# A change to a kernel

A Trainium2 kernel in raw Bass for eight cores. Each change is traced through the code before it is run; then its result is given, and at the end why.

## The inputs

From the reference program:

~~~python
D_MODEL = 1024
BATCH = 4
SEQ = 4096
DEPTH = 1
GRID_W = 64
HEAD_DIM = 64
D_ATTN = D_MODEL // 2
N_Q_HEADS = D_ATTN // HEAD_DIM
N_KV_HEADS = 2
Q_PER_KV = N_Q_HEADS // N_KV_HEADS
D_KV = N_KV_HEADS * HEAD_DIM
Q_BLOCK = 128
ROPE_THETA = 10000.0
AXIS_DIM = HEAD_DIM // 2
N_FREQ = AXIS_DIM // 2
D_LRU = D_MODEL // 2
LRU_BLOCKS = 8
LRU_BLOCK_W = D_LRU // LRU_BLOCKS
LRU_C = 8.0
CONV_W = 4
CONV_PAD = (2, 1)
N_DIR = 2
D_MIX = D_ATTN + D_LRU
D_IN = D_ATTN + 2 * D_KV + 2 * D_LRU
D_FF = 4 * D_MODEL
D_PLE = 256
NORM_EPS = 1e-6
def setup_inputs(seed: int = 0) -> dict:
    key = jax.random.key(seed)
    ks = jax.random.split(key, 24)
    f32 = jnp.float32
    nrm = lambda k, shape, s: jax.random.normal(k, shape, f32) * s
    gain = lambda k, shape: 1.0 + 0.02 * jax.random.normal(k, shape, f32)
    u = jax.random.uniform(ks[12], (DEPTH, N_DIR, D_LRU), f32, 0.9, 0.999)
    a0 = u ** (1.0 / LRU_C)
    lam = jnp.log(a0) - jnp.log1p(-a0)
    return {
        "x": nrm(ks[0], (BATCH, SEQ, D_MODEL), 1.0),
        "p": nrm(ks[1], (DEPTH, BATCH, SEQ, D_PLE), 1.0),
        "mix_norm": gain(ks[2], (DEPTH, D_MODEL)),
        "w_in": nrm(ks[3], (DEPTH, D_MODEL, D_IN), D_MODEL ** -0.5),
        "q_norm": gain(ks[4], (DEPTH, HEAD_DIM)),
        "k_norm": gain(ks[5], (DEPTH, HEAD_DIM)),
        "conv_w": nrm(ks[6], (DEPTH, CONV_W, D_LRU), CONV_W ** -0.5),
        "conv_b": nrm(ks[7], (DEPTH, D_LRU), 0.01),
        "lru_wa": nrm(ks[8], (DEPTH, N_DIR, LRU_BLOCKS, LRU_BLOCK_W, LRU_BLOCK_W), LRU_BLOCK_W ** -0.5),
        "lru_ba": nrm(ks[9], (DEPTH, N_DIR, D_LRU), 0.01),
        "lru_wx": nrm(ks[10], (DEPTH, N_DIR, LRU_BLOCKS, LRU_BLOCK_W, LRU_BLOCK_W), LRU_BLOCK_W ** -0.5),
        "lru_bx": nrm(ks[11], (DEPTH, N_DIR, D_LRU), 0.01),
        "lru_lambda": lam,
        "attn_out_norm": gain(ks[13], (DEPTH, D_ATTN)),
        "lru_out_norm": gain(ks[14], (DEPTH, D_LRU)),
        "w_out": nrm(ks[15], (DEPTH, D_MIX, D_MODEL), D_MIX ** -0.5),
        "mlp_norm": gain(ks[16], (DEPTH, D_MODEL)),
        "w_up": nrm(ks[17], (DEPTH, D_MODEL, D_FF), D_MODEL ** -0.5),
        "w_down": nrm(ks[18], (DEPTH, D_FF, D_MODEL), D_FF ** -0.5),
        "ple_norm": gain(ks[19], (DEPTH, D_MODEL)),
        "w_ple_gate": nrm(ks[20], (DEPTH, D_MODEL, D_MODEL), D_MODEL ** -0.5),
        "w_ple_proj": nrm(ks[21], (DEPTH, D_PLE, D_MODEL), D_PLE ** -0.5),
        "final_norm": gain(ks[22], (D_MODEL,)),
    }
~~~

## The kernel

This version passes the check below. Parts that the changes do not touch are left out, as marked.

~~~python
import numpy as np
import concourse.bass as bass
import concourse.mybir as mybir
from concourse.bass_utils import run_bass_kernel_spmd
F32 = mybir.dt.float32
BF16 = mybir.dt.bfloat16
ALU = mybir.AluOpType
AF = mybir.ActivationFunctionType
AX = mybir.AxisListType
D = 1024
S_FULL = 4096
TOK = 2048
D_IN = 1792
D_FF = 4096
EPS = 1e-6
N_CORES = 8
SCALE = 64 ** -0.5
TABLES = {"ln": "natural_log_exp_and_others", "tanh": "exp_and_others", "gelu": "gelu_and_others", "sqrt": "sqrt_and_others"}
P_MIX, P_MLP, P_PLE, P_CONV, P_CONVB, P_LBA, P_LBX, P_LAM, P_AG, P_LG, P_FG = 0, 8, 16, 24, 44, 48, 56, 64, 72, 76, 80
M_NB, M_TMP, M_THI, M_TLO, M_HBA, M_HBX, M_HCL = 16, 17, 24, 44, 64, 72, 80
class T:
    def __init__(self, nc, name, ncols, dt, at):
        self.ap = nc.alloc_sbuf_tensor_at(name, [128, ncols], dt, offset=at)[:, :]
        self.pstep = self.ap.ap[0][0]
        self.ncols = ncols
    def v(self, off, dims, p0=0, np_=128):
        return bass.AP(self.ap.tensor, self.ap.offset + p0 * self.pstep + off,
                       [[self.pstep, np_]] + [list(d) for d in dims])
    def c(self, lo, hi, p0=0, np_=128):
        return self.v(lo, [[1, hi - lo]], p0, np_)
    def full(self):
        return self.c(0, self.ncols)
    def rev(self, off, n):
        return self.v(off + n - 1, [[-1, n]])
class Place:
    def __init__(self, nc, at, end):
        self.nc, self.at, self.end = nc, at, end
    def take(self, name, ncols, dt):
        t = T(self.nc, name, ncols, dt, self.at)
        self.at += (ncols * (4 if dt == F32 else 2) + 63) // 64 * 64
        assert self.at <= self.end, (name, self.at, self.end)
        return t
class Count:
    def __init__(self, sem):
        self.sem, self.n = sem, 0
    def on(self, inst):
        inst.then_inc(self.sem, 1)
        self.n += 1
        return self.n
NIT = 512
GATES = [(cc_, 1, 3 - j_) if j_ < 4 else (cc_, 0, j_ - 4) for cc_ in range(4) for j_ in range(6)]
CONV_OF = [4 * cc_ + j_ if j_ < 4 else 4 * cc_ + 7 - j_ for cc_ in range(4) for j_ in range(6)]
N_SET = 6
ROOTS = 4
STEPS = [("conv", 0), ("conv", 1)]
for g_ in range(24):
    STEPS += [("gate", g_, 0), ("gate", g_, 1)]
    c_ = {0: 4 * (g_ // 6) + 3 if g_ >= 6 else 2, 1: 3 if g_ < 6 else None, 2: 4 * (g_ // 6) + 4, 3: 4 * (g_ // 6) + 5,
          5: 4 * (g_ // 6) + 6}.get(g_ % 6)
    if c_ is not None and c_ < 16:
        STEPS.append(("conv", c_))
STEP = {s_: k_ for k_, s_ in enumerate(STEPS)}
PAIR_OF = [(4, 0, 2, 6)[k_ % 4] for k_ in range(len(STEPS))]
def tail_units(tb):
    us = [("assq", tb), ("gap", 4.3)]
    us += [("out", tb, d) for d in range(8)]
    us += [("gap", 1.5)]
    us += [("up", tb, j) for j in range(4)] + [("hssq", tb, 0)] + [("up", tb, j) for j in range(4, 32)]
    us += [("down", tb, d, part) for d in range(8) for part in range(4)]
    us += [("gap", 3.0), ("hssq", tb, 1), ("pgate", tb, 0)]
    for d in range(1, 8):
        us += [("pgate", tb, d), ("proj", tb, d - 1)]
    us += [("proj", tb, 7), ("gap", 2.5), ("hssq", tb, 2)]
    return us
COST = {"lssq": 2.0, "assq": 0.86, "out": 1.72, "hssq": 1.72, "up": 1.72, "down": 1.72, "pgate": 1.72, "proj": 0.43}
def added(tb, k):
    return tb < 2 or (tb == 2 and k == 0)
def squares_until(tb, k):
    return sum(1 if added(t_, k) else 8 for t_ in range(tb + 1))
EMPTIES = {"lssq": "a", "assq": "a", "out": "d", "hssq": "a", "up": "a", "down": "d", "pgate": "d", "proj": "d", "qp": "d", "qt": "d"}
# ... lines 81 to 87 stand in the diff
    tot_, sum_ = sum(costs_), 0.0
    for u_, c_ in zip(us_, costs_):
# ... lines 90 to 98 stand in the diff
N_DOWN = sum(1 for u_ in REST if u_[0] == "down")
LAST = (REST[:4] + FOURTH[:1] + REST[4:N_DOWN] + FOURTH[1:5] + REST[N_DOWN:-1] + FOURTH[5:9] + REST[-1:] + FOURTH[9:])
BESIDE = {u_ for s_ in SLOTS for u_ in s_}
UNITS = [u_ for s_ in SLOTS for u_ in s_] + LAST
USE, EMPTIED, BANK, USE_BEFORE = {}, [], [], []
for i_, u_ in enumerate(UNITS):
    if u_[0] in EMPTIES:
        if u_[0] in ("down", "qp") and u_[-1]:
            USE[u_] = USE[u_[:-1] + (0,)]
            continue
        USE[u_] = k_ = len(EMPTIED)
        e_ = EMPTIES[u_[0]]
        EMPTIED.append((e_, 1 + sum(1 for x_, _ in EMPTIED if x_ == e_)))
        if i_ < len(UNITS) - len(LAST):
            BANK.append(6 + k_ % 2)
        else:
            BANK.append((6, 7, 0, 1, 2, 3)[k_ % 6])
        USE_BEFORE.append(max([j_ for j_ in range(k_) if BANK[j_] == BANK[k_]] + [-1]))
ROOT = {u_: i_ + 1 for i_, u_ in enumerate(u_ for u_ in UNITS if u_[0] in ("assq", "hssq"))}
def piece_of(u):
    at = {"out": 0, "up": 2, "down": 10, "pgate": 18}
    if u[0] not in at:
        return None
    return 20 * u[1] + at[u[0]] + (u[2] if u[0] == "down" else u[2] // 4)
PIECES = []
LAST_USE = {}
for u_ in UNITS:
    if piece_of(u_) is not None:
        if piece_of(u_) not in PIECES:
            PIECES.append(piece_of(u_))
        LAST_USE[piece_of(u_)] = USE[u_]
N_RING = 3
RING = {p_: (i_ % N_RING, i_ // N_RING + 1) for i_, p_ in enumerate(PIECES)}
def build_program():
    nc = bass.Bass("TRN2", target_bir_lowering=False)
    def din(name, shape):
        return nc.dram_tensor(name, list(shape), F32, kind="ExternalInput").ap()
    xT_d = din("xT", [D, S_FULL])
    pT_d = din("pT", [256, TOK])
    w_in = din("w_in", [D, D_IN])
    ropeC = din("ropeC", [S_FULL, 64])
    ropeS = din("ropeS", [S_FULL, 64])
    gqk = din("gqk", [1, 256])
    prm_d = din("prm", [128, 96])
    wbd_d = din("wbd", [16 * 128, 128])
    wst_d = din("wst", [20 * 128, 4096])
    w_proj = din("w_proj", [128, 2048])
    out_d = nc.dram_tensor("out", [D, TOK], F32, kind="ExternalOutput").ap()
    wqb_d = nc.dram_tensor("wqb", [128, 4096], BF16).ap()
    xb_d = nc.dram_tensor("xb", [3 * 128, 4096], BF16).ap()
    wbf_d = nc.dram_tensor("wbf", [20 * 128, 4096], BF16).ap()
    w_in_v = w_in.rearrange("(c p) n -> p c n", p=128)
    xT_v = xT_d.rearrange("(c p) n -> p c n", p=128)
    out_v = out_d.rearrange("(c p) n -> p c n", p=128)
    END = 229344
    K = Place(nc, 16512, END)
    identf = K.take("identf", 128, F32)
    identb = K.take("identb", 128, BF16)
    ones = K.take("ones", 128, BF16)
    onef = K.take("onef", 16, F32)
    prm = K.take("prm", 96, F32)
    gq = K.take("gq", 256, F32)
    misc = K.take("misc", 96, F32)
    thb = K.take("thb", 20, BF16)
    colQ = K.take("colQ", 16, F32)
    KT = [K.take(f"KT{i}", 512, BF16) for i in range(8)]
    VX = [K.take(f"VX{i}", 4 * 192, BF16) for i in range(8)]
    QT = [K.take(f"QT{i}", 4 * 512, BF16) for i in range(4)]
    WP = K.take("WP", 2048, BF16)
# ... lines 168 to 193 left out
    qnb = [A.take(f"qn{k}", 640, F32) for k in range(2)]
    t2b = [A.take(f"t2{k}", 640, F32) for k in range(2)]
    qrb = [A.take(f"qr{k}", 640, BF16) for k in range(2)] + [T(nc, "qr2", 640, BF16, dn_at)]
# ... lines 197 to 215 left out
    for i in range(N_SET):
# ... lines 217 to 219 left out
        LA.append(at_.take(f"la{i}", 1024, F32))
        LI.append(at_.take(f"li{i}", 1024, F32))
# ... lines 222 to 224 left out
    HB = C.take("HB", 2048, F32)
# ... lines 226 to 285 left out
    s_fp, s_fa, s_fd = sem("s_fp"), sem("s_fa"), sem("s_fd")
# ... lines 287 to 292 left out
    s_tq, s_sqq, s_ssf, s_srq, s_qnq, s_cpq, s_qrq = (sem("s_tq"), sem("s_sqq"), sem("s_ssf"), sem("s_srq"), sem("s_qnq"),
                                                      sem("s_cpq"), sem("s_qrq"))
# ... lines 295 to 308 left out
    with nc.Block() as block:
        @block.sync
        def _(e):
# ... lines 312 to 362 left out
            e.wait_ge(s_fp, USE["qt", 15] + 1)
            x_load(0)
            for n, w in enumerate(PIECES):
# ... lines 366 to 384 left out
        def _(e):
# ... lines 386 to 413 left out
            def rotate(t):
                blk, i, k = t // 4, t % 4, t % 2
                o, sl = with_q(blk), blk % 2
                sq_, qn, t2, qr = sqb[k], qnb[k], t2b[k], qrb[t % 3]
# ... lines 418 to 422 left out
                if o:
                    e.tensor_tensor(out=t2.v(0, [[256, 2], [32, 8], [1, 32]]), in0=qn.v(256, [[-256, 2], [32, 8], [1, 32]]),
                                    in1=GSq[sl].v(i * 64, [[32, 2], [0, 8], [1, 32]]), op=ALU.mult)
                q.on(e.tensor_tensor(out=t2.v(512, [[64, 2], [32, 2], [1, 32]]), in0=qn.v(576, [[-64, 2], [32, 2], [1, 32]]),
# ... lines 427 to 431 left out
                if o:
                    e.tensor_tensor(out=qr.v(0, [[32, 2], [64, 8], [1, 32]]), in0=sq_.v(0, [[256, 2], [32, 8], [1, 32]]),
                                    in1=t2.v(0, [[256, 2], [32, 8], [1, 32]]), op=ALU.add)
                e.tensor_tensor(out=qr.v(512, [[32, 2], [64, 2], [1, 32]]), in0=sq_.v(512, [[64, 2], [32, 2], [1, 32]]),
# ... lines 436 to 464 left out
            for k, s in enumerate(STEPS):
# ... lines 466 to 471 left out
            def lssq(tb):
                if tb == 0:
                    e.wait_ge(s_yg, 8)
                if tb >= 2:
                    e.wait_ge(s_fp, USE["lssq", tb - 2] + 1)
                for cc in range(4):
                    i_ = square(ylq[tb % 2].c(cc * 512, (cc + 1) * 512), YLF[cc].c(tb * 512, (tb + 1) * 512))
                i_.then_inc(s_ylq, 1)
            def qp(t, part):
                if part:
                    e.wait_ge(s_fd, EMPTIED[USE["qp", t, 0]][1])
                    square(sqf[t % 2].full(), qf[t % 2].full()).then_inc(s_sqq, 1)
            def qn(t):
                blk, i, k = t // 4, t % 4, t % 2
                e.wait_ge(s_tq, blk)
                e.wait_ge(s_qnq, t - 3)
                q.on(e.tensor_tensor(out=t2f[k].v(0, [[256, 2], [32, 8], [1, 32]]), in0=qnf[k].v(256, [[-256, 2], [32, 8], [1, 32]]),
                                     in1=tqS[blk - 1].v(i * 64, [[32, 2], [0, 8], [1, 32]]), op=ALU.mult))
                if t >= 7:
                    e.wait_ge(s_fp, USE["qt", t - 3] + 1)
                e.wait_ge(s_cpq, t - 3)
                e.wait_ge(q.sem, q.n)
                e.tensor_tensor(out=qrf[t % 3].v(0, [[32, 2], [64, 8], [1, 32]]), in0=sqf[k].v(0, [[256, 2], [32, 8], [1, 32]]),
                                in1=t2f[k].v(0, [[256, 2], [32, 8], [1, 32]]), op=ALU.add).then_inc(s_qrq, 1)
            def y_sq(u):
                if u >= 4:
                    e.wait_ge(s_fp, USE["assq", u // 4 - 1] + 1)
                e.wait_ge(s_y0, u + 1)
                square(ysq[u % 4].full(), y0[u % 4].full()).then_inc(s_ysq, 1)
            def h_sq(tb, d, k):
                if added(tb, k):
                    h_ = H[tb % 2].c(d * 512, (d + 1) * 512)
                    if d == 0:
                        q.on(square(sum_h.full(), h_))
                        return
                    q.on(square(sq_n[d % 2].full(), h_))
                    e.wait_ge(q.sem, q.n)
                    if d < 7:
                        q.on(e.tensor_tensor(out=sum_h.full(), in0=sum_h.full(), in1=sq_n[d % 2].full(), op=ALU.add))
                    else:
                        e.tensor_tensor(out=sum_b.full(), in0=sum_h.full(), in1=sq_n[d % 2].full(), op=ALU.add).then_inc(s_hs[k], 1)
                    return
                square(SQ_[tb].c(d * 512, (d + 1) * 512), H[tb % 2].c(d * 512, (d + 1) * 512)).then_inc(s_hs[k], 1)
            def out(tb, d):
                if d == 0:
                    if tb == 0:
                        e.wait_ge(s_yln, 16)
                    elif tb < 3:
                        e.wait_ge(s_fp, USE["hssq", tb - 1, 2] + 1)
                e.wait_ge(s_fd, EMPTIED[USE["out", tb, d]][1])
                h_sq(tb, d, 0)
            def up(tb, j):
                if j == 0:
                    if tb:
                        e.wait_ge(s_fp, USE["proj", tb - 1, 7] + 1)
                    e.dma_start(out=pb.v(0, [[512, 2], [1, 512]]),
                                in_=pT_d.rearrange("(c p) n -> p c n", p=128)[:, :, tb * 512:(tb + 1) * 512]).then_inc(d_pb, 16)
            def down(tb, d, part):
                if part == 3:
                    if d == 0:
                        e.wait_ge(s_fp, USE["hssq", tb, 0] + 1)
                    e.wait_ge(s_h2, 8 * tb + d + 1)
                    h_sq(tb, d, 1)
            def proj(tb, d):
                if d == 0:
                    e.wait_ge(s_fp, USE["hssq", tb, 1] + 1)
                e.wait_ge(s_h3, 8 * tb + d + 1)
                h_sq(tb, d, 2)
            def hssq(tb, k):
                if tb == 3 and k == 2:
                    e.wait_ge(s_r, ROOT["hssq", tb, 2])
# ... lines 543 to 549 stand in the diff
                for u in SLOTS[m] if m < PAIRS else []:
                    if u[0] in todo:
                        todo[u[0]](*u[1:])
            for u in LAST:
                if u[0] in todo:
                    todo[u[0]](*u[1:])
        @block.tensor
        def _(e):
            def mm(out, lhsT, rhs, start, stop):
                return e.matmul(out, lhsT=lhsT, rhs=rhs, start=start, stop=stop)
            def ssq(blk):
                e.wait_ge(s_sqx, blk + 1)
                if blk >= 5:
                    e.wait_ge(s_sqp, blk - 4)
                if blk:
                    e.wait_ge(s_col, blk)
                for c in range(8):
                    i_ = mm(PS(6, 0, [[1, 512]]), ones.full(), sqx.c(c * 512, (c + 1) * 512), c == 0, c == 7)
                i_.then_inc(s_ssq, 1)
            def cols(blk):
                e.wait_ge(s_l, blk + 1)
                for i in range(4):
                    i_ = mm(PS(6, i, [[1, 1]]), lb[blk % 2].c(i * 128, (i + 1) * 128, np_=1), onef.c(0, 1, np_=1), True, True)
                i_.then_inc(s_cpe, 1)
            def qk_transpose(t):
                e.wait_ge(s_qr, t + 1)
                if t >= 1:
                    e.wait_ge(s_qke, t)
                qr = qrb[t % 3]
                if with_q(t // 4):
                    for g in range(4):
                        e.transpose(out=PSB(7, g * 128, [[1, 128]]), in_=qr.c(g * 128, (g + 1) * 128), identity=identb.full())
                e.transpose(out=PSB(7, 512, [[1, 128]]), in_=qr.c(512, 640), identity=identb.full()).then_inc(s_qt, 1)
            def fm_group(blk, j, n):
                if n == 0:
                    e.wait_ge(s_winf, 8)
                if n == 4:
                    e.wait_ge(s_wing, 8)
                if n >= 2:
                    e.wait_ge(s_fme, n - 1)
                for c in range(8):
                    i_ = mm(PS(4 + n % 2, 0, [[1, 512]]), winf.c(c * 1024 + j * 128, c * 1024 + (j + 1) * 128),
                            xT[blk % 3].c(c * 512, (c + 1) * 512), c == 0, c == 7)
                i_.then_inc(s_fm, 1)
            def qkv(t):
                blk, i = t // 4, t % 4
                x_, b0 = xT[blk % 3], (t % 2) * 2
                if t == 0:
                    e.wait_ge(d_x0[0], 16)
                    e.wait_ge(d_x0[1], 16)
                elif i == 0:
                    e.wait_ge(d_xT[blk % 3], 16 * ((blk - 1) // 3 + 1))
                if t >= 2:
                    e.wait_ge(s_vx, t - 1)
                    e.wait_ge(s_qn, t - 1)
                for c in range(8):
                    if t == 0:
                        e.wait_ge(s_winq, c + 1)
                    if with_q(blk):
                        mm(PS(b0, 0, [[1, 512]]), x_.c(c * 512 + i * 128, c * 512 + (i + 1) * 128),
                           winq.c(c * 768, c * 768 + 512), c == 0, c == 7)
                    i_ = mm(PS(b0 + with_q(blk), 0, [[1, 256]]), x_.c(c * 512 + i * 128, c * 512 + (i + 1) * 128),
                            winq.c(c * 768 + 512, c * 768 + 768), c == 0, c == 7)
                i_.then_inc(s_qkv, 1)
            e.wait_ge(s_const, 1)
            ssq(0)
            qkv(0)
            cols(0)
            qkv(1)
            for n in range(4):
# ... lines 620 to 644 left out
            def qk(n):
# ... lines 646 to 648 left out
                if n == 128:
                    e.wait_ge(s_fd, EMPTIED[USE["qt", 15]][1])
# ... lines 651 to 682 left out
            def qp(t, part):
                u, blk, i = ("qp", t, part), t // 4, t % 4
# ... lines 685 to 692 left out
            def qt(t):
                u = ("qt", t)
# ... lines 695 to 700 left out
            def lssq(tb):
                u = ("lssq", tb)
# ... lines 703 to 707 left out
            def assq(tb):
                u = ("assq", tb)
# ... lines 710 to 731 left out
            def hssq(tb, k):
                u = ("hssq", tb, k)
# ... lines 734 to 742 left out
            def up(tb, j):
                u = ("up", tb, j)
# ... lines 745 to 752 left out
            def down(tb, d, part):
                u = ("down", tb, d, part)
# ... lines 755 to 775 left out
            def proj(tb, d):
                u = ("proj", tb, d)
# ... lines 778 to 784 left out
            todo = {"lssq": lssq, "assq": assq, "out": out, "hssq": hssq, "up": up,
                    "down": down, "pgate": pgate, "proj": proj, "qp": qp, "qt": qt}
# ... lines 787 to 804 left out
            for k, s in enumerate(STEPS):
# ... lines 806 to 835 left out
            for m in range(PAIRS):
# ... lines 837 to 841 left out
                for u in SLOTS[m]:
                    if u[0] in todo:
                        todo[u[0]](*u[1:])
                if m % 16 == 0:
                    pv(2 * m)
            for u in LAST:
                todo[u[0]](*u[1:])
        @block.scalar
        def _(e):
# ... lines 851 to 854 left out
            def table(*names):
                if not loaded or loaded[-1] not in names:
                    e.preload_act_table_set(TABLES[names[0]])
                    loaded.append(names[0])
            tmp = misc.c(M_TMP, M_TMP + 8)
            table("ln")
# ... lines 861 to 949 left out
                    logs(blk + 1)
                if t >= 4:
                    part2(t - 2)
                if t >= 24 and t % 2 == 0:
                    diagonals((t - 24) // 2)
            part2(30)
            part2(31)
            def gate(g, ty):
                cc, d, p = GATES[g]
                k, col = g % N_SET, d * 4 + cc
                if g >= N_SET:
                    e.wait_ge(s_scan, g - N_SET + 1)
                e.wait_ge(s_rp, STEP["gate", g, ty] + 1)
                table("tanh")
                act((LA, LI)[ty][k].full(), PB(("gate", g, ty)), AF.Tanh, scale=0.5,
                    bias=misc.c((M_HBA, M_HBX)[ty] + col, (M_HBA, M_HBX)[ty] + col + 1)).then_inc(s_ra, 1)
            def decay(g):
                cc, d, p = GATES[g]
                k, col = g % N_SET, d * 4 + cc
                table("tanh")
                e.wait_ge(s_ra, 2 * g + 1)
                act(LA[k].full(), LA[k].full(), AF.Exp, scale=misc.c(M_HCL + col, M_HCL + col + 1),
                    bias=misc.c(M_HCL + col, M_HCL + col + 1)).then_inc(s_aa, 1)
            def square(g):
                e.wait_ge(s_aa, g + 1)
                if g >= 3:
                    e.wait_ge(s_mul, g - 2)
                q.on(act(LR[g % 3].full(), LA[g % N_SET].full(), AF.Square))
                return q.n
            def root_of(g, n):
                e.wait_ge(q.sem, n)
                act(LR[g % 3].full(), LR[g % 3].full(), AF.Sqrt, scale=-0.25, bias=0.25).then_inc(s_sqt, 1)
            def roots(b):
                table("sqrt")
                g = ROOTS * b
                n = [square(g), square(g + 1)]
                for k in range(ROOTS):
                    root_of(g + k, n[k])
                    if k + 2 < ROOTS:
                        n.append(square(g + k + 2))
            gelu()
            e.wait_ge(s_msc, 1)
            for g in range(24):
                gate(g, 0)
                gate(g, 1)
                if g and g % ROOTS == 0:
                    roots(g // ROOTS - 1)
                decay(g)
            roots(24 // ROOTS - 1)
            def exp(n):
                e.wait_ge(s_qk, n + 1)
                if n == 0:
                    e.wait_ge(s_scan, 20)
                if n >= 4:
                    e.wait_ge(s_pv, n // 2 - 1)
                table("tanh", "ln")
                act(PT[n % 4].full(), PS(2 * (n % 2), 0, [[1, 1024]]), AF.Exp, scale=SCALE,
                    bias=misc.c(M_NB, M_NB + 1)).then_inc(s_exp, 1)
            def sums_out(u):
                e.wait_ge(s_pv, 16 * u + 16)
                if u >= 4:
                    e.wait_ge(s_yan, 4 * (u // 4))
                act(y0[u % 4].full(), PS(4, 0, [[1, 512]]), AF.Copy).then_inc(s_ua, 1)
            def lssq(tb):
                u = ("lssq", tb)
                table("ln")
                e.wait_ge(s_fp, USE[u] + 1)
                if tb >= 2:
                    e.wait_ge(s_yln, 4 * (tb - 1))
# ... lines 1019 to 1025 stand in the diff
                if t >= 6:
                    e.wait_ge(s_qnq, t - 5)
                q.on(act(ssf[k].c(8, 16), ssf[k].c(0, 8), AF.Ln, scale=1.0 / 64, bias=colQ.c(t, t + 1)))
                e.wait_ge(q.sem, q.n)
                act(ssf[k].c(16, 24), ssf[k].c(8, 16), AF.Exp, scale=-0.5).then_inc(s_srq, 1)
            def root(u, ri, scale, power):
                e.wait_ge(s_fp, USE[u] + 1)
                act(rr[ri % 2].full(), FB(u), AF.Ln, scale=scale, bias=EPS).then_inc(s_fa, 1)
                e.wait_ge(s_fa, EMPTIED[USE[u]][1])
                act(rr[ri % 2].full(), rr[ri % 2].full(), AF.Exp, scale=power).then_inc(s_r, 1)
            def assq(tb):
                table("ln")
                if tb == 0:
                    e.wait_ge(s_yln, 16)
                else:
                    e.wait_ge(s_fd, EMPTIED[USE["pgate", min(tb - 1, 1), 7]][1])
                root(("assq", tb), 0, 1.0 / 512, -0.5)
            def hssq(tb, k):
                table("ln")
                if k == 0 and tb:
                    e.wait_ge(s_o, 8 * tb)
                elif k == 1:
                    e.wait_ge(s_yan, 4 * tb + 4 if tb < 2 else 16)
                    if tb == 3:
                        e.wait_ge(s_fd, EMPTIED[USE["pgate", 2, 7]][1])
                elif k == 2:
                    e.wait_ge(s_fd, EMPTIED[USE["down", tb, 7, 3]][1])
                root(("hssq", tb, k), 1 + k, 1.0 / D, (-1.0, -0.5, -0.5)[k])
            def up(tb, j):
                m = 32 * tb + j
                e.wait_ge(s_fp, USE["up", tb, j] + 1)
                if m >= 2:
                    e.wait_ge(s_at, m - 1)
                act(rl[j % 2].full(), FB(("up", tb, j)), AF.Relu).then_inc(s_fa, 1)
            def h_bf(tb, gcol, d):
                act(HB_[tb].c(d * 512, (d + 1) * 512), H[tb % 2].c(d * 512, (d + 1) * 512), AF.Copy,
                    scale=prm.c(gcol + d, gcol + d + 1)).then_inc(s_hb, 1)
            def out_after(tb, d):
                if d == 0 and 0 < tb < 3:
                    e.wait_ge(s_fp, USE["pgate", tb - 1, 7] + 1)
                e.wait_ge(s_fd, EMPTIED[USE["out", tb, d]][1])
                h_bf(tb, P_MLP, d)
            def down_after(tb, d, part):
                if part == 3:
                    e.wait_ge(s_h2, 8 * tb + d + 1)
                    h_bf(tb, P_PLE, d)
            def pgate_after(tb, d):
                e.wait_ge(s_fd, EMPTIED[USE["pgate", tb, d]][1])
                table("tanh")
                act(gz[d % 2].full(), gz[d % 2].full(), AF.Tanh, scale=0.5).then_inc(s_gz, 1)
            def proj_after(tb, d):
# ... lines 1077 to 1083 stand in the diff
                if m < PAIRS:
                    exp(2 * m)
                if m and m % 16 == 0:
                    sums_out(m // 16 - 1)
                if m < PAIRS:
                    exp(2 * m + 1)
                for u in (SLOTS[m - 1] if m else []) + (LAST if m == PAIRS else []):
                    if before and before[0] in after:
                        after[before[0]](*before[1:])
                    if u[0] in todo:
                        todo[u[0]](*u[1:])
                    before = u
        @block.vector
        def _(e):
            q = Count(q_dve)
            def tt(out, in0, in1, op):
                return e.tensor_tensor(out=out, in0=in0, in1=in1, op=op)
            def ts(out, in0, s1, op0):
                return e.tensor_scalar(out=out, in0=in0, scalar1=s1, scalar2=None, op0=op0)
            def stt(out, in0, scalar, in1, op0, op1):
                return e.scalar_tensor_tensor(out=out, in0=in0, scalar=scalar, in1=in1, op0=op0, op1=op1)
            def sync(inst):
                e.wait_ge(q.sem, q.on(inst))
            e.wait_ge(d_prm, 32)
            ts(misc.c(M_HBA, M_HBA + 8), prm.c(P_LBA, P_LBA + 8), 0.5, ALU.mult)
            ts(misc.c(M_HBX, M_HBX + 8), prm.c(P_LBX, P_LBX + 8), 0.5, ALU.mult)
            q.on(e.tensor_copy(out=thb.full(), in_=prm.c(P_CONV, P_CONV + 20)))
            e.wait_ge(s_lam, 1)
            sync(ts(misc.c(M_HCL, M_HCL + 8), misc.c(M_TMP, M_TMP + 8), -4.0, ALU.mult))
            q.on(e.tensor_copy(out=misc.c(M_THI, M_THI + 20), in_=thb.full()))
            e.tensor_reduce(out=misc.c(M_TMP, M_TMP + 1), in_=gq.c(0, 64), axis=AX.X, op=ALU.max, apply_absolute_value=True)
            sync(e.tensor_reduce(out=misc.c(M_TMP + 1, M_TMP + 2), in_=gq.c(128, 192), axis=AX.X, op=ALU.max,
                                 apply_absolute_value=True))
            q.on(tt(misc.c(M_TLO, M_TLO + 20), prm.c(P_CONV, P_CONV + 20), misc.c(M_THI, M_THI + 20), ALU.subtract))
            sync(tt(misc.c(M_NB, M_NB + 1), misc.c(M_TMP, M_TMP + 1), misc.c(M_TMP + 1, M_TMP + 2), ALU.mult))
            ts(misc.c(M_NB, M_NB + 1), misc.c(M_NB, M_NB + 1), -8.0, ALU.mult).then_inc(s_msc, 1)
            def tabs(blk):
                sl = blk % 2
                e.wait_ge(d_tab[sl], 32 * (blk // 2 + 1))
                if blk >= 2:
                    e.wait_ge(s_qr, 4 * (blk - 1))
                tC, tS = tabC[sl].v(0, [[64, 4], [1, 64]]), tabS[sl].v(0, [[64, 4], [1, 64]])
                if with_q(blk):
                    tt(GCq[sl].v(0, [[64, 4], [1, 64]]), tC, gq.v(0, [[0, 4], [1, 64]]), ALU.mult)
                    tt(GSq[sl].v(0, [[64, 4], [1, 64]]), tS, gq.v(64, [[0, 4], [1, 64]]), ALU.mult)
                tt(GCk[sl].v(0, [[64, 4], [1, 64]]), tC, gq.v(128, [[0, 4], [1, 64]]), ALU.mult)
                tt(GSk[sl].v(0, [[64, 4], [1, 64]]), tS, gq.v(192, [[0, 4], [1, 64]]), ALU.mult).then_inc(s_tab, 1)
            def part1(t):
                o, k = with_q(t // 4), t % 2
                sq_, sst = sqb[k], sstb[k]
                e.wait_ge(s_sq, t + 1)
                if o:
                    e.tensor_reduce(out=sst.c(0, 8), in_=sq_.v(0, [[32, 8], [256, 2], [1, 32]]), axis=AX.XY, op=ALU.add)
                e.tensor_reduce(out=sst.c(8, 10), in_=sq_.v(512, [[32, 2], [64, 2], [1, 32]]), axis=AX.XY,
                                op=ALU.add).then_inc(s_ss, 1)
            def part2(t):
                blk, i, k = t // 4, t % 4, t % 2
                o, sl = with_q(blk), blk % 2
                b0 = (t % 2) * 2
                ko = 512 if o else 0
                sq_, qn, sst = sqb[k], qnb[k], sstb[k]
                e.wait_ge(s_srt, t + 1)
                if o:
                    tt(qn.v(0, [[256, 2], [32, 8], [1, 32]]), PS(b0, 0, [[256, 2], [32, 8], [1, 32]]),
                       sst.v(20, [[0, 2], [1, 8], [0, 32]]), ALU.mult)
                tt(qn.v(512, [[64, 2], [32, 2], [1, 32]]), PS(b0, ko, [[64, 2], [32, 2], [1, 32]]),
                   sst.v(28, [[0, 2], [1, 2], [0, 32]]), ALU.mult).then_inc(s_qn, 1)
                e.wait_ge(s_qn, t + 1)
                e.wait_ge(s_tab, blk + 1)
                if o:
                    tt(sq_.v(0, [[256, 2], [32, 8], [1, 32]]), qn.v(0, [[256, 2], [32, 8], [1, 32]]),
                       GCq[sl].v(i * 64, [[32, 2], [0, 8], [1, 32]]), ALU.mult)
                i_ = tt(sq_.v(512, [[64, 2], [32, 2], [1, 32]]), qn.v(512, [[64, 2], [32, 2], [1, 32]]),
# ... lines 1157 to 1160 left out
                t2, qr = t2b[k], qrb[t % 3]
                e.wait_ge(s_qr, max(t - 1, 4))
                n_ = q.on(tt(t2.v(512, [[64, 2], [32, 2], [1, 32]]), qn.v(576, [[-64, 2], [32, 2], [1, 32]]),
# ... lines 1164 to 1166 left out
                tt(qr.v(512, [[32, 2], [64, 2], [1, 32]]), sq_.v(512, [[64, 2], [32, 2], [1, 32]]),
# ... lines 1168 to 1236 left out
            def scan(g):
# ... lines 1238 to 1245 left out
                if d == 0:
                    init = HF[0].c(1023, 1024) if p else 0.0
                    o_, a_, u_ = hf.full(), la.full(), li.full()
                else:
                    init = 0.0 if p == 3 else HB.c(1024, 1025) if p == 0 else HF[(j - 1) % 2].c(0, 1)
                    o_ = hf.rev(0, 1024) if p >= 2 else HB.rev(p * 1024, 1024)
                    a_, u_ = la.rev(0, 1024), li.rev(0, 1024)
                e.tensor_tensor_scan(out=o_, data0=a_, data1=u_, initial=init, op0=ALU.mult,
# ... lines 1254 to 1298 left out
            def qp(t, part):
                if part:
                    if t >= 6:
                        e.wait_ge(s_sqq, t - 5)
                    e.wait_ge(s_fp, USE["qp", t, 0] + 1)
                    e.tensor_copy(out=qf[t % 2].full(), in_=FB(("qp", t, 0))).then_inc(s_fd, 1)
            def qs(t):
                k = t % 2
                if t % 4 == 0:
                    b = t // 4 - 1
                    e.wait_ge(d_tq[b], 32)
                    for t_, o in ((tqC[b], 0), (tqS[b], 64)):
                        i_ = tt(t_.v(0, [[64, 4], [1, 64]]), t_.v(0, [[64, 4], [1, 64]]), gq.v(o, [[0, 4], [1, 64]]), ALU.mult)
                    i_.then_inc(s_tq, 1)
                if t >= 6:
                    e.wait_ge(s_srq, t - 5)
                e.wait_ge(s_sqq, t - 3)
                e.tensor_reduce(out=ssf[k].c(0, 8), in_=sqf[k].v(0, [[32, 8], [256, 2], [1, 32]]), axis=AX.XY,
                                op=ALU.add).then_inc(s_ssf, 1)
            def qn(t):
# ... lines 1319 to 1324 left out
                   ssf[k].v(16, [[0, 2], [1, 8], [0, 32]]), ALU.mult).then_inc(s_qnq, 1)
                e.wait_ge(s_qnq, t - 3)
                tt(sqf[k].v(0, [[256, 2], [32, 8], [1, 32]]), qnf[k].v(0, [[256, 2], [32, 8], [1, 32]]),
                   tqC[blk - 1].v(i * 64, [[32, 2], [0, 8], [1, 32]]), ALU.mult).then_inc(s_cpq, 1)
            def qt(t):
                u, blk, i = ("qt", t), t // 4, t % 4
                e.wait_ge(s_fp, USE[u] + 1)
                e.tensor_copy(out=QT[blk].v(i * 128, [[512, 4], [1, 128]]),
                              in_=PSB(BANK[USE[u]], 0, [[128, 4], [1, 128]])).then_inc(s_fd, 1)
            def lssq(tb):
                e.wait_ge(s_rl, tb + 1)
                e.wait_ge(s_yg, 8)
                for cc in range(4):
                    stt(GX[cc].c(tb * 512, (tb + 1) * 512), YLF[cc].c(tb * 512, (tb + 1) * 512),
                        prm.c(P_LG + cc, P_LG + cc + 1), rlt[tb % 2].full(), ALU.mult, ALU.mult).then_inc(s_yln, 1)
            def assq(tb):
                if tb == 0:
                    e.wait_ge(s_yln, 16)
                e.wait_ge(s_r, ROOT["assq", tb])
                for g in range(4):
                    stt(yan[g].full(), y0[g].full(), prm.c(P_AG + g, P_AG + g + 1), rr[0].full(), ALU.mult,
                        ALU.mult).then_inc(s_yan, 1)
            def h(tb, d):
                return H[tb % 2].c(d * 512, (d + 1) * 512)
            def out(tb, d):
                u = ("out", tb, d)
                e.wait_ge(s_fp, USE[u] + 1)
                e.wait_ge(d_hx[tb % 2], 16 * (tb // 2 + 1))
                tt(h(tb, d), FB(u), h(tb, d), ALU.add).then_inc(s_fd, 1)
            def up_after(tb, j):
                e.wait_ge(s_fa, EMPTIED[USE["up", tb, j]][1])
                tt(AT.c(j * 512, (j + 1) * 512), rl[j % 2].full(), rl[j % 2].full(), ALU.mult).then_inc(s_at, 1)
            def down(tb, d, part):
                if part < 3:
                    return
                u = ("down", tb, d, 3)
                e.wait_ge(s_r, ROOT["hssq", tb, 0])
                if d >= 2:
                    e.wait_ge(s_h2, 8 * tb + d - 1)
                elif tb:
                    e.wait_ge(s_h3, 8 * tb)
                e.wait_ge(s_fp, USE[u] + 1)
                tt(gz[d % 2].full(), FB(u), rr[1].full(), ALU.mult).then_inc(s_fd, 1)
                e.wait_ge(s_fd, EMPTIED[USE[u]][1])
                tt(h(tb, d), h(tb, d), gz[d % 2].full(), ALU.add).then_inc(s_h2, 1)
            def pgate(tb, d):
                u = ("pgate", tb, d)
                e.wait_ge(s_r, ROOT["hssq", tb, 1])
                if d < 2:
                    e.wait_ge(s_h2, 8 * tb + 8)
                else:
                    e.wait_ge(s_h3, 8 * tb + d - 1)
                e.wait_ge(s_fp, USE[u] + 1)
                tt(gz[d % 2].full(), FB(u), rr[0].full(), ALU.mult).then_inc(s_fd, 1)
            def proj(tb, d):
                u = ("proj", tb, d)
                e.wait_ge(s_gz, 8 * tb + d + 1)
                e.wait_ge(s_fp, USE[u] + 1)
                stt(gz[d % 2].full(), gz[d % 2].full(), 1.0, FB(u), ALU.add, ALU.mult).then_inc(s_fd, 1)
                e.wait_ge(s_fd, EMPTIED[USE[u]][1])
                stt(h(tb, d), gz[d % 2].full(), 0.5, h(tb, d), ALU.mult, ALU.add).then_inc(s_h3, 1)
            def hssq(tb, k):
                if k == 2:
                    e.wait_ge(s_r, ROOT["hssq", tb, 2])
                    e.wait_ge(s_h3, 8 * tb + 8)
                    if tb == 3:
                        e.wait_ge(s_fg, 8)
                        for d in range(0, 8, 2):
                            tt(fgh[d].full(), fgh[d].full(), rr[1].full(), ALU.mult).then_inc(s_o, 1)
# ... lines 1394 to 1400 stand in the diff
            for m in range(PAIRS + 2):
                if m and m % 16 == 0:
                    sums_out(m // 16 - 1)
                for u in SLOTS[m] if m < PAIRS else []:
                    if u[0] in todo:
                        todo[u[0]](*u[1:])
                    if before and before[0] in after:
                        after[before[0]](*before[1:])
                    before = u
                if m >= 16 and m % 16 < 2:
                    recip(m // 16 - 1, 2 * (m % 16))
                    recip(m // 16 - 1, 2 * (m % 16) + 1)
            for u in LAST:
                if u[0] in todo:
                    todo[u[0]](*u[1:])
                if before and before[0] in after:
                    after[before[0]](*before[1:])
                before = u
    return nc
def _rope_tables_local(t):
    rows = S_FULL // 64
    pos = np.arange(S_FULL)
    row = (pos // 64).astype(np.float32)
    col = (pos % 64).astype(np.float32)
    inv = (np.float32(10000.0) ** (-np.arange(16, dtype=np.float32) / np.float32(16))).astype(np.float32)
    ang_r = row[:, None] * inv[None, :]
    ang_c = col[:, None] * inv[None, :]
    cs = np.stack([np.cos(ang_r), np.cos(ang_c)], axis=1).astype(np.float32)
    sn = np.stack([np.sin(ang_r), np.sin(ang_c)], axis=1).astype(np.float32)
    C = np.concatenate([cs.reshape(S_FULL, 32), cs.reshape(S_FULL, 32)], axis=1)
    Sg = np.concatenate([-sn.reshape(S_FULL, 32), sn.reshape(S_FULL, 32)], axis=1)
    if t == 0:
        order = np.arange(S_FULL)
    else:
        order = np.concatenate([np.arange(4095, 2047, -1), np.arange(2047, -1, -1)])
    return np.ascontiguousarray(C[order]), np.ascontiguousarray(Sg[order])
def _perm_sai(v64):
    v = np.asarray(v64).reshape(2, 2, 16)
    perm = v.transpose(1, 0, 2).reshape(64)
    swap = v[:, ::-1, :].transpose(1, 0, 2).reshape(64)
    return perm, swap
def prep_inputs(inp):
    f = lambda a: np.ascontiguousarray(np.asarray(a, dtype=np.float32))
    x = f(inp["x"])
    p = f(inp["p"])[0]
    w_in = f(inp["w_in"])[0]
    qcols = np.zeros(512, np.int64)
    for s in range(2):
        for hp in range(8):
            head = (hp % 2) * 4 + hp // 2
            for a in range(2):
                for i in range(16):
                    qcols[s * 256 + hp * 32 + a * 16 + i] = head * 64 + a * 32 + s * 16 + i
    kcols = np.zeros(128, np.int64)
    for s in range(2):
        for h in range(2):
            for a in range(2):
                for i in range(16):
                    kcols[s * 64 + h * 32 + a * 16 + i] = 512 + h * 64 + a * 32 + s * 16 + i
    cols = np.concatenate([qcols, kcols, np.arange(640, D_IN)])
    w_in_p = np.ascontiguousarray(w_in[:, cols])
    gqp, gqs = _perm_sai(f(inp["q_norm"])[0])
    gkp, gks = _perm_sai(f(inp["k_norm"])[0])
    gqk = np.concatenate([gqp, gqs, gkp, gks])[None, :].astype(np.float32)
    def pc(v, n):
        return np.asarray(v, np.float32).reshape(n, 128).T
    conv_w = f(inp["conv_w"])[0]
    attn_g = f(inp["attn_out_norm"])[0].reshape(8, 64)
    ag = np.zeros((128, 4), np.float32)
# ... lines 1470 to 1488 left out
    for t in range(2):
# ... lines 1490 to 1513 left out
        for e in range(2):
            for ty, wsrc in enumerate((wa, wx)):
# ... lines 1516 to 1521 left out
    for c in range(N_CORES):
# ... lines 1523 to 1531 left out
        in_maps.append(m)
# ... lines 1533 to 1549 left out
~~~

## The check

Each version is built for the chip and then run in the instruction-level simulator with its race detector on. The run must end, and the outputs must be finite and agree with the reference within bounds. A version can fail by a data race, a semaphore race, a deadlock, NaN or inf, wrong values, a read of memory that it has not written, or a refusal by the build. The simulator fills memory that was never written with NaN and refuses most reads of bytes that still belong to an earlier tile.

## Change 1, to the kernel above

~~~diff
--- before.py
+++ after.py
@@ -81,7 +81,7 @@
 PAIRS = NIT // 2
 THIRD = tail_units(2)
 CUT = THIRD.index(("down", 2, 6, 0))
-WINDOWS = [([("lssq", tb_) for tb_ in range(4)], 20, 52), (tail_units(0), 67, 131), (tail_units(1), 131, 195), (THIRD[:CUT], 195, 256)]
+WINDOWS = [(tail_units(0), 67, 131), (tail_units(1), 131, 195), (THIRD[:CUT], 195, 256)]
 SLOTS = [[] for _ in range(PAIRS)]
 for us_, lo_, hi_ in WINDOWS:
     costs_ = [u_[1] if u_[0] == "gap" else 0.22 if u_[0] == "hssq" and added(*u_[1:]) else COST[u_[0]] for u_ in us_]
@@ -90,9 +90,13 @@
         if u_[0] != "gap":
             SLOTS[min(hi_ - 1, lo_ + int((hi_ - lo_) * sum_ / tot_))].append(u_)
         sum_ += c_
+for tb_, p_ in enumerate((9, 11, 14, 17)):
+    SLOTS[(0, 0, 10, 12)[tb_]].append(("lsq", tb_))
+    SLOTS[p_].append(("lssq", tb_))
+    SLOTS[p_ + 3].append(("ln", tb_))
 for t_ in range(4, 16):
-    p_ = 9 + round(3.6 * (t_ - 4))
-    for u_, o_ in ((("qp", t_, 0), 0), (("qp", t_, 1), 1), (("qs", t_), 2), (("qn", t_), 4), (("qt", t_), 7)):
+    p_ = 11 + round(3.6 * (t_ - 4))
+    for u_, o_ in ((("qp", t_, 0), 0), (("qp", t_, 1), 1), (("qs", t_), 2), (("qr", t_), 3), (("qn", t_), 5), (("qt", t_), 10)):
         SLOTS[p_ + o_].append(u_)
 REST = [u_ for u_ in THIRD[CUT:] if u_[0] != "gap"]
 FOURTH = [u_ for u_ in tail_units(3) if u_[0] != "gap"]
@@ -543,7 +547,7 @@
                     e.wait_ge(s_fg, 8)
                     for d in range(1, 8, 2):
                         e.tensor_tensor(out=fgh[d].full(), in0=fgh[d].full(), in1=rr[1].full(), op=ALU.mult).then_inc(s_op, 1)
-            todo = {"lssq": lssq, "out": out, "up": up, "down": down, "proj": proj, "hssq": hssq, "qp": qp, "qn": qn}
+            todo = {"lsq": lssq, "out": out, "up": up, "down": down, "proj": proj, "hssq": hssq, "qp": qp, "qn": qn}
             for m in range(PAIRS + 3):
                 if m >= 18 and (m - 18) % 16 == 0:
                     y_sq((m - 18) // 16)
@@ -1019,7 +1023,7 @@
                 act(rlt[tb % 2].full(), FB(u), AF.Ln, scale=1.0 / 512, bias=EPS).then_inc(s_fa, 1)
                 e.wait_ge(s_fa, EMPTIED[USE[u]][1])
                 act(rlt[tb % 2].full(), rlt[tb % 2].full(), AF.Exp, scale=-0.5).then_inc(s_rl, 1)
-            def qs(t):
+            def qr(t):
                 k = t % 2
                 table("ln")
                 e.wait_ge(s_ssf, t - 3)
@@ -1077,7 +1081,7 @@
                 if tb == 3:
                     e.wait_ge(s_h3, 8 * tb + d + 1)
                     act(fgh[d].full(), H[1].c(d * 512, (d + 1) * 512), AF.Copy, scale=prm.c(P_FG + d, P_FG + d + 1)).then_inc(s_fg, 1)
-            todo = {"lssq": lssq, "assq": assq, "hssq": hssq, "up": up, "qs": qs}
+            todo = {"lssq": lssq, "assq": assq, "hssq": hssq, "up": up, "qr": qr}
             after = {"out": out_after, "down": down_after, "pgate": pgate_after, "proj": proj_after}
             before = None
             for m in range(PAIRS + 1):
@@ -1394,7 +1398,7 @@
                         return
                     for d in range(8):
                         stt(h(tb, d), h(tb, d), prm.c(P_FG + d, P_FG + d + 1), rr[1].full(), ALU.mult, ALU.mult).then_inc(s_o, 1)
-            todo = {"lssq": lssq, "assq": assq, "out": out,
+            todo = {"ln": lssq, "assq": assq, "out": out,
                     "down": down, "pgate": pgate, "proj": proj, "hssq": hssq, "qp": qp, "qs": qs, "qn": qn, "qt": qt}
             after = {"up": up_after}
             before = None
~~~

### Trace

1. The hunks, in order.
 - `WINDOWS` loses its first entry, the four `lssq` units spread over slots 20 to 52.
 - A new loop places `("lsq", tb)` in slots 0, 0, 10, 12, `("lssq", tb)` in 9, 11, 14, 17, and `("ln", tb)` three slots after `lssq`. The q chain starts at 11 instead of 9. Offsets are now qp 0 and 1, qs 2, a new `qr` 3, qn 5, qt 10.
 - GpSimd `todo`: `lssq` is keyed `lsq` (ylq, s_ylq).
 - ScalarE: `qs` is renamed `qr` (ssf, s_srq), both def and `todo`.
 - VectorE `todo`: `lssq` is keyed `ln` (GX, s_yln).

2. Slots. 3.6 times (t-4), rounded, gives starts 11, 15, 18, 22, 25, 29, 33, 36, 40, 43, 47, 51 for t = 4..15. The qt slots are 21, 25, 28, 32, 35, 39, 43, 46, 50, 53, 57, 61. Slot 14 holds ln1, lssq2, qr4; slot 17 holds ln2, lssq3, qs5; slot 12 holds ln0, lsq3, then `("qp",4,1)`.

3. Do the new names disturb `USE`, `EMPTIED`, `ROOT` or pieces? `if u_[0] in EMPTIES` skips lsq, ln and qr; `piece_of` returns None for them; `ROOT` takes only assq and hssq. TensorE's slot loop tests `if u[0] in todo`, and its unguarded loop over `LAST` gets only `tail_units` entries. No stray count.

4. Does s_fp still rise in `USE` order? A qp takes its number at part 0 but finishes at part 1, so no other PSUM unit may fall between. Slot 11: lssq1 is appended before qp4. qp4 11/12, lssq2 14, qp5 15/16, lssq3 17, qp6 18/19, qt4 21, qp7 22/23. Slot 25 has qt5 ahead of qp8, because t=5 appends first; slot 43 has qt10 ahead of qp13. At the end come qt12 50, qp15 51/52, qt13 53. None is split. VectorE empties qp at part 1, and no qt lies between, so its s_fd numbering matches as well.

5. PSUM banks. k=0 lssq0 bank 6, k=1 lssq1 bank 7, k=2 qp4 bank 6, k=3 lssq2 bank 7, k=4 qp5 bank 6, k=5 lssq3 bank 7, k=6 qp6 bank 6, k=7 qt4 bank 7. `USE_BEFORE` is recomputed from this order. TensorE's waits on it lie in left-out lines, as does the handling of the -1 now met by lssq. Earlier the first use was qp4, also in slot 9. The last gate step, k=63, sits in banks 6 and 7; ScalarE reads it before exp(0), and TensorE consumes exps before slot 9.

6. The split squares: is ylq safe when written at slot 0? GpSimd has `if tb == 0: e.wait_ge(s_yg, 8)`, so YLF is complete first. tb=1 goes to the other half, `ylq[tb % 2]`. lsq2 in slot 10 has `e.wait_ge(s_fp, USE["lssq", tb - 2] + 1)`, here 1, met by lssq0 in slot 9. lsq3 in slot 12 waits for 2, met in slot 11. So ylq is not overwritten while read. The placement of ylq is left out; s_yg at 8 stands after the LRU outputs, and buffers of the q chain and attention were already live beside ylq in the old window.

7. rlt and GX. ScalarE runs `SLOTS[m-1]`, so lssq 0..3 run at m = 10, 12, 15, 18. tb=2 has `e.wait_ge(s_yln, 4 * (tb - 1))` = 4, given by ln0 in VectorE slot 12; tb=3 waits for 8, from ln1 in slot 14. VectorE's ln waits `s_rl, tb + 1`: ln0 in 12 after m=10, ln1 in 14 after m=12, ln2 in 17 after m=15, ln3 in 20 after m=18. Every edge points backward in slots, and the four increments per tb cover all four reads of rlt. VectorE also waits `s_yg, 8` before overwriting GX.

8. A cycle through TensorE? qp4 in slot 11 needs bank 6 emptied by ScalarE at m=10. There exp(21) asks s_pv for 21//2-1 = 9, the pair m=8, which TensorE issues before slot 11. lssq2 in 14 needs lssq1 emptied at m=12; lssq3 in 17 needs m=15; qt4 in 21 needs m=18. VectorE's sums_out at m=16 depends on TensorE near m=16, before qp6 in 18 needs VectorE's slot 16. No cycle appears in the printed lines.

9. The q chain with the new offsets, t=4. The qf copy on VectorE and the square on GpSimd are in slot 12, qs in 13, qr on ScalarE at m=15 (`s_ssf, t - 3` = 1), qn in 16, qt in 21. Edges run forward. For reuse at distance two, t=6 writes sqf[0] in GpSimd slot 19, after GpSimd's qn(4) in slot 16; what orders them is a chain through VectorE: GpSimd's square of t=5, issued behind qn(4), raises s_sqq, and VectorE's qs(5) waits for that before its copy for qp6 raises the s_fd that GpSimd waits for. The smallest start difference is 7, so qn(t-2) always falls at least three slots ahead of `("qp", t, 1)`.
 On VectorE the same gap puts qn, with its own `e.wait_ge(s_qnq, t - 3)`, ahead of the next write of qf, and that wait protects qf, if qn reads qf there, as its left-out lines suggest. For ssf, qs has `s_srq, t - 5` and qr has `s_qnq, t - 5`, guarding both ends.

10. qrf has three buffers while qt is later. GpSimd qn(7) in slot 27 waits `USE["qt", 4] + 1`, slot 21; qn(10) in 38 waits for qt7 in 32; qn(15) in 56 waits for qt12 in 50. A wait never meets a later slot. The reader waits for Pool's s_qrq in left-out lines 695 to 700.

11. QT's deadline. qt15 moves to slot 61. TensorE's n=128 belongs to pair 64 and carries `e.wait_ge(s_fd, EMPTIED[USE["qt", 15]][1])`. The exact lookahead of qk is left out, but two score buffers limit it to about one pair, so it issues after 61. The tail window starts at 67, and `x_load(0)` follows the same unit through s_fp. Order holds.

12. Activation tables: lssq and qr call `table("ln")`, and exp accepts `"tanh", "ln"`. The ln set, natural_log_exp_and_others, holds both exp and ln according to the Trainium skill's ScalarE activation page, so no exp meets a missing function.

13. Do all stages still run once? lsq, lssq (TensorE and ScalarE), ln, qs (VectorE), qr (ScalarE), qn (both) and qt all find a `todo` key. s_yln reaches 16 at slot 20, well before `assq` asks for it.

14. Weighing. No printed line yields a race, cycle or wrong order. The riskiest new access is the early write of ylq from slot 0, closed by `e.wait_ge(s_yg, 8)` and, on reuse, by the s_fp wait on lssq(tb-2). The residue is the unseen bank wait for lssq as first user. The forecast is a pass.

Verdict before the run: it passes the check (chance of passing: 87 in 100).

### Result

The version passed the check.

## Why change 1 passed

A near version failed with a data race:

~~~text
RaceCondition: Single-core race (core 0)
READ(qf0_202) without proper synchronization with prior op WRITE(qf0_202) which is DVE instruction #404, but this READ is only synchronized with DVE instructions through #403.
Prior Instruction I-21680 : DVE TensorCopy out=[dt.float32@qf0_202_set:[[512, 128], [1, 512]]] in=[dt.float32@ps_set+3072:[[4096, 128], [1, 512]]]  update:S[s_fd]++1
Current Instruction I-777 :  PL TensorTensor out=[dt.float32@sqf0_204_set:[[512, 128], [1, 512]]] in=[dt.float32@qf0_202_set:[[512, 128], [1, 512]], dt.float32@qf0_202_set:[[512, 128], [1, 512]]] op=AluOpType.mult  update:S[s_sqq]++1
~~~

From that version to this one:

~~~diff
--- before.py
+++ after.py
@@ -91,11 +91,11 @@
             SLOTS[min(hi_ - 1, lo_ + int((hi_ - lo_) * sum_ / tot_))].append(u_)
         sum_ += c_
-for tb_, p_ in enumerate((9, 11, 16, 18)):
+for tb_, p_ in enumerate((9, 11, 14, 17)):
     SLOTS[(0, 0, 10, 12)[tb_]].append(("lsq", tb_))
     SLOTS[p_].append(("lssq", tb_))
     SLOTS[p_ + 3].append(("ln", tb_))
 for t_ in range(4, 16):
-    p_ = 12 + round(3.6 * (t_ - 4))
-    for u_, o_ in ((("qp", t_, 0), 0), (("qp", t_, 1), 1), (("qs", t_), 2), (("qr", t_), 3), (("qn", t_), 5), (("qt", t_), 8)):
+    p_ = 11 + round(3.6 * (t_ - 4))
+    for u_, o_ in ((("qp", t_, 0), 0), (("qp", t_, 1), 1), (("qs", t_), 2), (("qr", t_), 3), (("qn", t_), 5), (("qt", t_), 10)):
         SLOTS[p_ + o_].append(u_)
 REST = [u_ for u_ in THIRD[CUT:] if u_[0] != "gap"]
~~~

The easiest place to break is the order of q units on VectorE. A `qp` takes its `EMPTIED` number at part 0, but VectorE copies and increments `s_fd` only at part 1. Pool then runs `e.wait_ge(s_fd, EMPTIED[USE["qp", t, 0]][1])` and squares `qf`. A `qt`, emptied on the same `s_fd`, must therefore not fall between the two parts. This rule comes from the code.

In the near version, starts were `12 + round(3.6 * (t_ - 4))` and `qt` came at +8. Slot 20 held qt4, appended first, then part 1 of qp6, whose part 0 was in 19. qp6 had the earlier number, yet qt4 copied first and its increment met Pool's wait for qp6. The message fits: the `qf0_202` read is ordered only through DVE #403, while the TensorCopy that writes it is #404. Likely #403 is the qt4 copy; of the later tiles, all but qp10 and qp15 split alike.

With start 11 and `qt` at +10, the part-1 slots are 12, 16, 19, 23, 26, 30, 34, 37, 41, 44, 48, 52, and the `qt` slots 21, 25, 28, 32, 35, 39, 43, 46, 50, 53, 57, 61. None coincide. Slots 25 and 43 share a part 0, but there the `qt` is appended first. The kernel before the change, with start 9 and +7, had no such meeting either.

The trace in hindsight. The forecast was right. Step 4 decided it, naming both the number taken at part 0 and the `s_fd` order. Its rule is too wide: "no other PSUM unit may fall between" is false for the earlier passing kernel, where lssq1 in slot 28 preceded part 1 of qp9, begun in 27. lssq empties on `s_fa`, so `s_fd` kept its order, and VectorE's `lssq` first waited for `s_rl`. The other recounted numbers hold.

Steps 5, 6, 8, 9, 10 and 11 rested partly on left-out lines: bank waits, `ylq`'s placement, the `pv` order, `qf`'s reader, the `qt` wait and the `qk` lookahead. The pass settles these doubts in the checker only; no chip run is shown.

To carry over. When schedule slots move units whose semaphore number is fixed at their first part but whose increment comes at a later part, list every unit on that same semaphore and check that none is issued between the parts, append order within a slot included, unless each waiter for that number is otherwise ordered after the unit's own increment, as VectorE was by `s_rl` above.
